# A change to a kernel

A Trainium2 kernel in raw Bass. Each change is traced through the code before it is run; then its result is given, and at the end why.

## The inputs

From the reference program:

~~~python
D_MODEL = 1024
BATCH = 1
SEQ = 512
DEPTH = 2
DEC_BATCH = 1
DEC_SEQ = 32
PAST_LEN = 1024
CHUNK = 64
Q_BLOCK = 128
D_PLE = 256
SB_HEADS = 8
SB_HEAD_DIM = 64
MLA_HEADS = 8
MLA_NOPE = 64
MLA_ROPE = 32
MLA_V = 64
KV_LORA = 128
D_FF = 2816
CONV_W = 3
ROPE_THETA = 10000.0
EPS = 1e-6
SB_W = SB_HEADS * SB_HEAD_DIM
MLA_QW = MLA_HEADS * (MLA_NOPE + MLA_ROPE)
MLA_OW = MLA_HEADS * MLA_V
IN_COLS = 3 * SB_W + MLA_QW + KV_LORA + MLA_ROPE + 2 * D_MODEL
SPLIT_POINTS = (SB_W, 2 * SB_W, 3 * SB_W, 3 * SB_W + MLA_QW, 3 * SB_W + MLA_QW + KV_LORA,
                3 * SB_W + MLA_QW + KV_LORA + MLA_ROPE, 3 * SB_W + MLA_QW + KV_LORA + MLA_ROPE + D_MODEL)
SB_SCALE = SB_HEAD_DIM ** -0.5
MLA_SCALE = (MLA_NOPE + MLA_ROPE) ** -0.5
kernel_name = 'stickbreak_mla_convffn_stream_step'
~~~

The reference program's inputs, by name, type and shape:

~~~text
x_prompt: float32 [1, 512, 1024]
x_sample: float32 [1, 32, 1024]
p_prompt: float32 [2, 1, 512, 256]
p_sample: float32 [2, 1, 32, 256]
cache_sb_k: float32 [2, 1, 1024, 8, 64]
cache_sb_v: float32 [2, 1, 1024, 8, 64]
cache_mla_ckv: float32 [2, 1, 1024, 128]
cache_mla_krope: float32 [2, 1, 1024, 32]
state_ffn_conv: float32 [2, 1, 2, 5632]
w_in: float32 [2, 1024, 4512]
ckv_gain: float32 [2, 128]
w_uk: float32 [2, 128, 8, 64]
w_uv: float32 [2, 128, 8, 64]
w_proj_sb: float32 [2, 512, 1024]
w_proj_mla: float32 [2, 512, 1024]
w_out: float32 [2, 1024, 1024]
g_pre_mix: float32 [2, 1024]
g_post_mix: float32 [2, 1024]
g_pre_ffn: float32 [2, 1024]
g_post_ffn: float32 [2, 1024]
w_up: float32 [2, 1024, 5632]
conv_w: float32 [2, 3, 5632]
conv_b: float32 [2, 5632]
w_down: float32 [2, 2816, 1024]
w_ple_gate: float32 [2, 1024, 1024]
w_ple_proj: float32 [2, 256, 1024]
~~~

## The kernel

This version passes the check below. Parts that the changes do not touch are left out, as marked.

~~~python
from contextlib import ExitStack
import concourse.bass as bass
import numpy as np
from concourse import mybir
F32 = mybir.dt.float32
F32R = mybir.dt.float32r
BF16 = mybir.dt.bfloat16
ALU = mybir.AluOpType
ACT = mybir.ActivationFunctionType
P = 128
DEPTH = 2
D = 1024
KT = D // P
SEQ, DEC, PAST = 512, 32, 1024
T = SEQ + DEC
HT = T // 2
# ... lines 17 to 22 left out
DFF = 2816
FT = DFF // P
PLE = 256
EPS = 1e-6
SB_SCALE = SD ** -0.5
MLA_SCALE = (NOPE + ROPE) ** -0.5
# ... lines 29 to 32 left out
RAW_SLOTS, W_SLOTS = 2, 3
RW = 24448
# ... lines 35 to 38 left out
def _up(i):
    return [c for j in range(_F0[i], _F0[i + 1]) for c in (("upg", j), ("upv", j))]
def _down(i):
    return [("down", i, j) for j in range(KT)]
FFN = _up(0) + _up(1) + _down(0) + _up(2) + _down(1) + _down(2)
CHUNKS += FFN + [(n, j) for j in range(KT) for n in ("pleg", "plep")]
CHUNK_AT = {c: n for n, c in enumerate(CHUNKS)}
STREAM = [("c", 0), ("kr", 0), ("q", 0), ("k", 0), ("v", 0), ("v", 1), ("q", 1), ("k", 1), ("ukuv", 0), ("qr", 0),
          ("v", 2), ("q", 2), ("k", 2), ("qr", 1), ("K", 0), ("K", 1), ("v", 3), ("V", 0), ("V", 1), ("q", 3), ("k", 3),
          ("qn", 0), ("ga", 0), ("gb", 0), ("qn", 1), ("K", 2), ("K", 3), ("ga", 1), ("V", 2), ("V", 3), ("gb", 1),
          ("qn", 2), ("qn", 3), ("ga", 2), ("gb", 2), ("ga", 3), ("CR", 0), ("CR", 1), ("CT", 0), ("CT", 1), ("gb", 3),
          ("proj", 0), ("CC", 0), ("proj", 1)]
MIXES = [("yb", 0), ("yb", 1), ("ga", 4), ("gb", 4), ("ya", 2), ("yb", 2), ("ga", 5), ("gb", 5), ("ya", 3), ("yb", 3),
# ... lines 52 to 58 stand in the diff
CACHES = [c for c in STREAM if c[0] in ("K", "V", "CC")]
LOADS = [sum(KT // 2 if STREAM[m][0] == "v" else 1 for m in range(n % RAW_SLOTS, n + 1, RAW_SLOTS)) for n in range(len(STREAM))]
def chunk_floats(c):
    if c[0] == "down":
# ... lines 63 to 66 left out
V_GPM, V_GQM, V_GPF, V_GQF = 0, KT, 2 * KT, 3 * KT
V_CW = 4 * KT
V_CB = V_CW + 3 * 2 * FT
V_CG = V_CB + 2 * FT
V_ST = V_CG + 1
NV = V_ST + 2 * 2 * FT + 1
C_ONES, C_ID = 0, P
# ... lines 74 to 78 left out
def build(nc, x_in, p_in, wstream, vec, kc, vc, cct, cc, krc, consts, trig,
          y_out, k_out, v_out, c_out, kr_out, conv_out):
    top = ExitStack()
    with top:
        def sb(name, shape, dt=F32, stack=top):
            return stack.enter_context(nc.sbuf_tensor(name, shape, dt))
        ps = top.enter_context(nc.psum_tensor("ps", [P, 8, 512], F32))
        xT = sb("xT", [P, KT, T])
        con = sb("con", [P, 2 * P])
        ones = con[:, C_ONES:C_ONES + P]
        ident = con[:, C_ID:C_ID + P]
        masks = sb("masks", [P, 5, P], BF16)
        epsb = sb("epsb", [P, 1])
        ident_b = masks[:, 0]
# ... lines 93 to 99 stand in the diff
        mix = sb("mix", [P, 6, T + 4])
        rstd = sb("rstd", [P, T])
        acc = sb("acc", [P, T])
        vv = sb("vv", [P, NV])
# ... lines 104 to 108 left out
        fT = A[:, :].rearrange("p (k t) -> p k t", t=T)
        xf = xT[:, :].rearrange("p k t -> p (k t)")
        def carve(buf, off, *dims):
            n = int(np.prod(dims))
            assert off + n <= buf.shape[1], (off, n)
            ap = buf[:, off:off + n]
            if len(dims) == 1:
                return ap
            names = "abcde"[:len(dims)]
            s = {names[i]: dims[i] for i in range(1, len(dims))}
            return ap.rearrange(f"p ({' '.join(names)}) -> p {' '.join(names)}", **s)
# ... lines 120 to 142 left out
        qr_smp = reg(b5, 2, 2, P)
        ql_smp = reg(b5 + 4 * P, 2, MH, DEC)
        ctok = reg(b5 + 4 * P + 2 * MH * DEC, 2, P)
        ukuv = reg(b5 + 6 * P + 2 * MH * DEC, 2, CW)
# ... lines 147 to 152 stand in the diff
        cr_s = [ukT, reg(b4, 2, PAST // 2)]
        SW = PAST + DEC
        bt = carve(xf, 0, 2, SW)
        om = carve(xf, 2 * SW, 2, SW + 1)
        o_tok = carve(rstd, 0, 2, 2 * P)
        rsum, negmax, top3 = small[:, 0:4], small[:, 4:8], small[:, 8:11]
        cos, sin = mix[:, 0, 0:T], mix[:, 1, 0:T]
        sq = [mix[:, 2, 0:T], mix[:, 3, 0:T]]
        tmp = [mix[:, 4, 0:T], mix[:, 5, 0:T]]
# ... lines 162 to 168 stand in the diff
            i, n = t[1] % 4, t[0] == "gb"
            if i < 2:
                return mix[:, 2 * n + i, 0:T]
            o = 2 * SW + (2 * (i - 2) + n) * T
            return xf[:, o:o + T]
        def halves(ap):
            return ap.rearrange("p (h n) -> p h n", h=2)
# ... lines 176 to 191 left out
        with ExitStack() as st:
            pre = {n: st.enter_context(nc.semaphore(n)) for n in
# ... lines 194 to 213 left out
            def _(act):
# ... lines 215 to 222 left out
                nc.scalar.activation(halves(rstd[:]), ps[:, 0:2, 0:HT], ACT.Ln, bias=epsb[:],
                                     scale=1.0 / D).then_inc(pre["logs"], 1)
# ... lines 225 to 270 left out
        EVENTS = []
        def whole(*tiles):
            for t in tiles:
                EVENTS.append(("open", t))
                EVENTS.append(("done", t))
# ... lines 276 to 282 left out
        for s in range(STEPS):
# ... lines 284 to 288 left out
            whole(*after(s))
            some(fills(s))
        whole(("ya", 0), ("ol", 0))
        EVENTS.append(("open", ("ya", 1)))
# ... lines 293 to 310 stand in the diff
                    last[i] = t
# ... lines 312 to 318 stand in the diff
            return ps[:, BANKS[t][i]]
        def both(t, n):
            i, j = BANKS[t]
# ... lines 322 to 330 stand in the diff
        for t in PT:
            act_upto.append(act_upto[-1] + readers(t)[0])
            dve_upto.append(dve_upto[-1] + readers(t)[1])
        def aread(t):
            return act_upto[AT[t] + 1]
        def dread(t):
            return dve_upto[AT[t] + 1]
        def last_tile(c):
            if c[0] == "proj":
                return ("yb", c[1])
            return c
# ... lines 342 to 354 stand in the diff
            raw_in = [st.enter_context(nc.semaphore(f"raw_in{i}")) for i in range(RAW_SLOTS)]
            block = st.enter_context(nc.Block())
            @block.sync
            def _(sp_):
# ... lines 359 to 372 left out
                def load_to(n):
                    while state[0] < n:
# ... lines 375 to 377 left out
                        if i >= RAW_SLOTS:
                            sp_.wait_ge(S["w_lo"], i - RAW_SLOTS + 1)
# ... lines 380 to 385 left out
                        else:
                            if c[0] in ("K", "V"):
                                dst = dst.rearrange("p (b n) -> p b n", b=CB if c[0] == "K" else CB // 2)
                            sp_.dma_start(dst, source(c)).then_inc(raw_in[i % RAW_SLOTS], 16)
                        state[0] += 1
                x_dram = y_out.rearrange("(k p) t -> p k t", p=P)
                sp_.dma_start(vv[:], vec[layer]).then_inc(S["vec_in"], 16)
                load_to(RAW_SLOTS)
                sp_.dma_start(mix[:, 0:2, 0:T], trig.rearrange("p (a t) -> p a t", a=2)).then_inc(S["trig_in"], 16)
                sp_.wait_ge(S["norm_done"], KT)
                sp_.dma_start(x_dram, xT[:]).then_inc(S["x_st"], 16)
                load_to(ST_AT[("out", 3)])
# ... lines 398 to 407 stand in the diff
            @block.gpsimd
            def _(pool):
                PINNED = {("ukuv", 0): ukuv, ("CT", 0): ct_s[0], ("CT", 1): ct_s[1], ("CR", 0): cr_s[0], ("CR", 1): cr_s[1]}
                for c, ch in enumerate(STREAM):
# ... lines 412 to 414 left out
                    if ch == ("CR", 0):
                        pool.wait_ge(S["p_done"], AT[("kv", PAIRS - 1)] + 1)
                    elif ch == ("CR", 1):
                        pool.wait_ge(S["p_done"], AT[("sv", 1)] + 1)
                    elif ch[0] == "CT":
                        pool.wait_ge(S["z_done"], start("m", PAIRS - 1))
                        pool.wait_ge(S["p_done"], AT[("ql", PAIRS - 2)] + 1)
                    elif ch not in PINNED and RING_AT[ch] >= W_SLOTS:
                        old = RING[RING_AT[ch] - W_SLOTS]
                        if old in CACHES:
                            pool.wait_ge(S["cache_used"], CACHES.index(old) + 1)
                        else:
                            pool.wait_ge(S["p_done"], AT[last_tile(old)] + 1)
                    nc.gpsimd.tensor_copy(dst[:, 0, 0:w], raw[:, c % RAW_SLOTS, 0:w]).then_inc(S["w_hi"], 1)
# ... lines 429 to 439 stand in the diff
                def tile(t):
                    act.wait_ge(S["p_done"], AT[t] + 1)
                    return ptile(t)
                def rsqrt(t, n):
                    z = tile(t)
# ... lines 445 to 459 stand in the diff
                    z = tile(t)
                    n = t[1]
                    if t[0] == "q":
                        for r in range(2):
# ... lines 464 to 466 left out
                        ac(halves(qk[:, n % 2, 0, 0]), z, ACT.Copy, scale=SB_SCALE).then_inc(S["act_read"], 1)
                    else:
                        if n > 0:
                            act.wait_ge(S["k_st"], 16 * n)
                        ac(halves(kraw), z, ACT.Copy).then_inc(S["k_raw"], 1)
                        ac(k_tail[:, 0, n], z[:, 1, HT - DEC:HT], ACT.Copy)
                        ac(halves(qk[:, n % 2, 1, 0]), z, ACT.Copy).then_inc(S["act_read"], 1)
                        act.wait_ge(S["k_raw"], n + 1)
                        act.dma_start(k_out[layer, n * P:(n + 1) * P], kraw).then_inc(S["k_st"], 16)
                def c_tile():
                    z = tile(("c", 0))
                    ac(halves(craw), z, ACT.Copy).then_inc(S["c_raw"], 1)
                    ac(halves(sq[0]), z, ACT.Square).then_inc(S["act_read"], 1)
# ... lines 480 to 602 left out
                def exponents(s):
# ... lines 604 to 607 left out
                    if br == "M":
                        ac(bt[:, i, PAST:SW], bank(tail(s))[:, 0:DEC], ACT.Exp, bias=negmax[:, 2 * i:2 * i + 1],
                           scale=MLA_SCALE, accum_out=rsum[:, 2 * i + 1:2 * i + 2])
                        ac(wide(bt[:, i, 0:PAST]), z_view(s, 512), ACT.Exp, bias=negmax[:, 2 * i:2 * i + 1],
                           scale=MLA_SCALE, accum_out=rsum[:, 2 * i:2 * i + 1]).then_inc(S["e_done"], 1)
                        return
                    for r in range(2):
                        ins = ac(pr_view(s, w)[:, r], z_view(s, w)[:, r], ACT.Exp, bias=negmax[:, 2 * i + r:2 * i + r + 1],
                                 scale=MLA_SCALE, accum_out=rsum[:, 2 * i + r:2 * i + r + 1])
# ... lines 617 to 667 left out
                def sigmoid_late(t):
                    act.wait_ge(S["act_read"], aread(t))
                    ac(gate_at(t), gate_at(t), ACT.Sigmoid).then_inc(S["sig0"], 1)
                nc.scalar.preload_act_table_set("sigmoid_and_others")
                sigmoid_late(LATE[0])
                act.wait_ge(S["p_done"], AT[("ol", 0)] + 1)
                ac(ol_s[:, 0], bank(("ol", 0))[:, 0:2 * P], ACT.Copy).then_inc(S["act_read"], 1)
                sigmoid_late(LATE[1])
                act.wait_ge(S["p_done"], AT[("uvs", 0)] + 1)
# ... lines 677 to 684 left out
                for n, j in MIXES:
                    if n == "yb":
                        act.wait_ge(S["mi_raw"], j + 1)
                        ac(mixin[:, 0, j], tmp[0], ACT.Copy).then_inc(S["mi_hi"], 1)
# ... lines 689 to 725 stand in the diff
                       bias=vv[:, V_CB + f:V_CB + f + 1]).then_inc(S["conv0"], 1)
                def g_place(j):
                    i = 0 if j < _F0[1] else 1 if j < _F0[2] else 2
                    return i, g_s[i % 2], j - _F0[i]
                def g_high(j):
                    act.wait_ge(S["g_raw"], j + 1)
                    i, g, k = g_place(j)
                    if i == 2:
                        act.wait_ge(S["p_done"], AT[("down", 0, KT - 1)] + 1)
                    ac(g[:, 0, k], gt, ACT.Copy).then_inc(S["g_hi"], 1)
                act.wait_ge(S["zeroed"], 3)
                for part in (0, 1, "d0", 2, "d1", "d2"):
                    if part in (0, 1, 2):
                        for j in range(_F0[part], _F0[part + 1]):
                            u_tile(("upg", j))
                            if j > _F0[part]:
                                g_high(j - 1)
                            u_tile(("upv", j))
                            act.wait_ge(S["conv2"], 2 * j + 1)
                            ac(gel, uc[0], ACT.Gelu_apprx_tanh).then_inc(S["gelu_done"], 1)
                        g_high(j)
                    elif part == "d0":
                        for j in range(KT):
                            z = tile(("down", 0, j))
                            ac(halves(fT[:, j]), z, ACT.Copy).then_inc(S["act_read"], 1)
# ... lines 751 to 778 stand in the diff
                act.wait_ge(S["c_st"], 16)
                act.wait_ge(S["kr_st"], 16)
                act.wait_ge(S["rstd_done"], 5)
            @block.vector
            def _(dve):
                v = nc.vector
                steps = [0]
                def link(ins):
                    steps[0] += 1
                    ins.then_inc(S["dve_step"], 1)
                    dve.wait_ge(S["dve_step"], steps[0])
                def lo(dst, src, hi, sem, scale=1.0):
# ... lines 791 to 805 stand in the diff
                    for j in range(KT + 1):
                        if j < KT:
                            if j >= 2:
                                dve.wait_ge(S["xn_lo"], n0 + j - 1)
                            v.scalar_tensor_tensor(tmp[j % 2], xT[:, j], vv[:, gain + j:gain + j + 1], rstd[:],
                                                   ALU.mult, ALU.mult).then_inc(S["norm_done"], 1)
                        if j > 0:
                            dve.wait_ge(S["xn_hi"], n0 + j)
                            lo(xn[:, 1, j - 1], tmp[(j - 1) % 2], xn[:, 0, j - 1], "xn_lo")
                v.memset(q_smp.bitcast(F32), 0.0).then_inc(S["zeroed"], 1)
                v.memset(qr_smp.bitcast(F32), 0.0).then_inc(S["zeroed"], 1)
                dve.wait_ge(S["vec_in"], 16)
                normed(0, V_GPM, None)
                def qk_tile(t):
                    n = t[1]
                    dve.wait_ge(S["act_read"], aread(t))
# ... lines 822 to 861 left out
                    lo(halves(qn[:, t[1] % 2, 1]), ptile(t), halves(qn[:, t[1] % 2, 0]), "dve_read")
# ... lines 863 to 1006 left out
                    v.tensor_tensor(halves(g), ptile(t), halves(g), ALU.mult).then_inc(S["dve_read"], 1)
                def gated_b(j):
# ... lines 1009 to 1013 left out
                    v.tensor_tensor(halves(tmp[1]), ptile(t), halves(gate_at(("gb", j))), ALU.mult).then_inc(S["dve_read"], 1)
                    dve.wait_ge(S["dve_read"], dread(t))
                    if j > 0:
                        dve.wait_ge(S["mi_lo"], j)
                    v.tensor_tensor(tmp[0], tmp[1], gate_at(("ga", j)), ALU.add).then_inc(S["mi_raw"], 1)
                    dve.wait_ge(S["mi_hi"], j + 1)
                    lo(mixin[:, 1, j], tmp[0], mixin[:, 0, j], "mi_lo")
                gated_a(0)
                dve.wait_ge(S["act_read"], aread(("ol", 0)))
                lo(ol_s[:, 1], bank(("ol", 0))[:, 0:2 * P], ol_s[:, 0], "dve_read")
                dve.wait_ge(S["act_read"], aread(("uvs", 0)))
                z = bank(("uvs", 0))
                for r in range(2):
                    lo(o_ml[64 * r:64 * r + 64, 1, :, SEQ:T],
                       z[64 * r:64 * r + 64, 0:MH * DEC]
                       .rearrange("p (t c) -> p t c", t=PAIRS)[:, :, DEC * r:DEC * r + DEC],
                       o_ml[64 * r:64 * r + 64, 0, :, SEQ:T], "dve_read" if r else None)
                gated_a(1)
                for n, j in MIXES:
                    if n == "ya":
# ... lines 1034 to 1066 stand in the diff
                    dve.wait_ge(S["conv0"], n + 1)
                    link(v.scalar_tensor_tensor(uc[w], uext[w][:, 1:T + 3], vv[:, V_CW + 2 * FT + f:V_CW + 2 * FT + f + 1],
                                                uc[w], ALU.mult, ALU.add))
                    v.scalar_tensor_tensor(uc[w], uext[w][:, 2:T + 4], vv[:, V_CW + 4 * FT + f:V_CW + 4 * FT + f + 1],
                                           uc[w], ALU.mult, ALU.add).then_inc(S["conv2"], 1)
# ... lines 1072 to 1083 stand in the diff
                            v.tensor_tensor(gt[:, 0:SEQ], gel[:, 0:SEQ], uc[1][:, 0:SEQ], ALU.mult)
                            v.tensor_tensor(gt[:, SEQ:T], gel[:, SEQ + 2:T + 2], uc[1][:, SEQ + 2:T + 2],
                                            ALU.mult).then_inc(S["g_raw"], 1)
                        g_low(part, _F0[part + 1] - 1)
                    elif part != "d0":
                        i = int(part[1])
                        for j in range(KT):
                            t = ("down", i, j)
                            if i == 1:
                                dve.wait_ge(S["act_read"], aread(("down", 0, j)))
                            else:
                                dve.wait_ge(S["dve_read"], dread(("down", 1, j)))
# ... lines 1096 to 1120 stand in the diff
                def banks_free(t):
                    ra = max([aread(o) for o in BEFORE[t]], default=0)
                    rd = max([dread(o) for o in BEFORE[t]], default=0)
                    if ra:
                        pe.wait_ge(S["act_read"], ra)
                    if rd:
                        pe.wait_ge(S["dve_read"], rd)
                def project(t, chunk, rhs, nk, k0=0, ready=None, ks=None):
                    ks = range(nk) if ks is None else ks
                    if ks[0] == 0:
                        banks_free(t)
                        pe.wait_ge(S["w_lo"], ST_AT[chunk] + 1)
                    w = wsp[:, RING_AT[chunk] % W_SLOTS]
                    z = ptile(t)
                    for k in ks:
                        if ready is not None:
                            pe.wait_ge(S[ready[0]], ready[1] + k + 1)
                        for x, y in PARTS:
                            for h in range(2):
                                mm = pe.matmul(z[:, h], w[:, x, (k0 + k) * P:(k0 + k + 1) * P],
                                               rhs[:, y, k, h * HT:(h + 1) * HT],
                                               start=(k == 0 and (x, y) == (0, 0)), stop=(k == nk - 1 and x == 1))
                    if ks[-1] == nk - 1:
                        mm.then_inc(S["p_done"], 1)
# ... lines 1145 to 1150 stand in the diff
                    for h in range(2):
                        mm = pe.matmul(z[:, h], ones, src[:, h * HT:(h + 1) * HT], start=True, stop=True)
                    mm.then_inc(S["p_done"], 1)
                def sb_scores(n):
# ... lines 1155 to 1161 left out
                    if qb == 0:
                        pe.wait_ge(S["dve_read"], dread(("k", t)))
# ... lines 1164 to 1167 left out
                    for r in range(2):
                        mm = pe.matmul(ps[:, ZB + 2 * (n % 2) + r, qb * P:w], masks[:, 1], ident_b, start=False, stop=True,
                                       skip_group_check=True)
# ... lines 1171 to 1268 left out
                def ql_tile(t):
                    banks_free(t)
                    pe.wait_ge(S["dve_read"], dread(("qn", t[1])))
                    for i, (x, y) in enumerate(PARTS):
                        for r in range(2):
                            mm = pe.matmul(bank(t, r)[:, 0:DEC], ukuv[64 * r:64 * r + 64, x, t[1] * P:(t[1] + 1) * P],
                                           qn[64 * r:64 * r + 64, t[1] % 2, y, SEQ:T], start=(i == 0), stop=(i == 2),
                                           skip_group_check=True)
# ... lines 1277 to 1377 left out
                mm.then_inc(S["p_done"], 1)
                project(("ya", 1), ("proj", 1), o_sb, PAIRS, ks=range(0, 2))
                banks_free(("uvs", 0))
                pe.wait_ge(S["dve_read"], dread(("ol", 0)))
# ... lines 1382 to 1386 left out
                mm.then_inc(S["p_done"], 1)
                project(("ya", 1), ("proj", 1), o_sb, PAIRS, ks=range(2, 4))
                for n, j in MIXES:
                    if n == "ya":
                        project((n, j), ("proj", j), o_sb, PAIRS)
                    elif n == "yb":
                        if j == 0:
                            pe.wait_ge(S["dve_read"], dread(("uvs", 0)))
                        project((n, j), ("proj", j), o_ml, PAIRS, PAIRS)
                    else:
# ... lines 1397 to 1429 stand in the diff
                for sem in sems[i::4]:
                    engine.sem_clear(sem)
            nc.all_engine_barrier()
        with ExitStack() as st:
# ... lines 1434 to 1436 left out
            def _(sp_):
                sp_.dma_start(y_out.rearrange("(k p) t -> p k t", p=P), xT[:]).then_inc(y_st, 16)
                sp_.wait_ge(y_st, 16)
# ... lines 1440 to 1460 left out
def _stream(w):
# ... lines 1462 to 1465 left out
    def tiles(cols):
# ... lines 1467 to 1506 left out
def kernel(**inputs):
# ... lines 1508 to 1537 left out
    for name, x in ins.items():
        x = np.ascontiguousarray(x)
        arrays[f"in_{name}"] = x
        args.append(nc.dram_tensor(f"in_{name}", x.shape, mybir.dt.from_np(x.dtype), kind="ExternalInput").ap())
    for name, shape in outs.items():
        args.append(nc.dram_tensor(f"out_{name}", shape, F32, kind="ExternalOutput").ap())
# ... lines 1544 to 1549 left out
    kr = r["out_kr_out"].transpose(0, 2, 1)[:, None]
    cv = r["out_conv_out"].transpose(0, 3, 2, 1).reshape(DEPTH, 1, 4, 2 * DFF)
    halves = []
    for lo, hi in ((0, SEQ), (SEQ, T)):
# ... lines 1554 to 1558 left out
~~~

## The check

Each version is built for the chip and then run in the instruction-level simulator with its race detector on. The run must end, and the outputs must be finite and agree with the reference within bounds. A version can fail by a data race, a semaphore race, a deadlock, NaN or inf, wrong values, a read of memory that it has not written, or a refusal by the build. The simulator fills memory that was never written with NaN and refuses most reads of bytes that still belong to an earlier tile. The race detector takes semaphore waits and drains, with what follows from them, as order. Queue order serves between TensorE's matmuls and transposes, except in the row-tile case below; on another engine it does not order a compute instruction's write after an earlier compute instruction's read, whatever the distance. It also counts as data races, when nothing orders them, two engines on one PSUM bank and 32-partition quadrant, reads included; two matmuls from different row tiles of one tiling mode into one bank and quadrant; and two Pool instructions in which different Q7 cores both read or both write the same 16 partitions, the cores being counted from each operand's start partition. A wait on an engine's compute instruction covers its earlier compute instructions. Most reads of SBUF or PSUM bytes last written under another tensor's name are refused, padding included.

## Change 1, to the kernel above

~~~diff
--- before.py
+++ after.py
@@ -52,7 +52,8 @@
          ("ga", 6), ("gb", 6), ("ya", 4), ("yb", 4), ("ga", 7), ("gb", 7), ("ya", 5), ("yb", 5), ("ya", 6), ("yb", 6),
          ("ya", 7), ("yb", 7)]
 STREAM += [("proj", j) if n == "ya" else (n, j) for n, j in MIXES if n != "yb"]
-STREAM += [("out", j) for j in range(KT)] + FFN + [c for j in range(KT) for c in (("pleg", j), ("plep", j))]
+STREAM += [("out", j) for j in range(KT)] + [("plep", j) for j in range(KT // 2)] + FFN
+STREAM += [("plep", j) for j in range(KT // 2, KT)] + [("pleg", j) for j in range(KT)]
 ST_AT = {c: n for n, c in enumerate(STREAM)}
 RING = [c for c in STREAM if c[0] not in ("ukuv", "CT", "CR")]
 RING_AT = {c: n for n, c in enumerate(RING)}
@@ -93,7 +94,9 @@
         raw = sb("raw", [P, RAW_SLOTS, CW])
         wsp = sb("wsp", [P, W_SLOTS, 2, CW], F32R)
         xn = sb("xn", [P, 2, KT, T], F32R)
-        R = sb("R", [P, RW], F32R)
+        with ExitStack() as shared:
+            R = sb("R", [P, RW], F32R, shared)
+        RF = sb("RF", [P, RW])
         with ExitStack() as shared:
             Ar = sb("Ar", [P, KT * T], F32R, shared)
         A = sb("A", [P, KT * T])
@@ -147,6 +150,7 @@
         mixin = reg(b + 2 * PAIRS * T, 2, KT, T)
         g_s = [reg(0, 2, 8, T), reg(16 * T, 2, 8, T)]
         p_s = reg(32 * T, 2, 2, T)
+        ple = carve(RF, 36 * T, KT, T)
         qn = carve(Ar, 0, 2, 2, T)
         qr = carve(Ar, 4 * T, 2, 2, T)
         ct_s = [carve(Ar, 0, 2, PAST // 2), reg(b2, 2, PAST // 2)]
@@ -162,7 +166,7 @@
         kraw, vraw = sq
         craw, rope = acc[:, :], tmp
         uext = [mix[:, 0], mix[:, 1]]
-        uc = [mix[:, 2, 0:T + 2], mix[:, 3, 0:T + 2]]
+        uc = [ps[:, b:b + 2].rearrange("p b n -> p (b n)")[:, 0:T + 2] for b in (4, 6)]
         gel = mix[:, 4, 0:T + 2]
         gt = mix[:, 5, 0:T]
         def gate_at(t):
@@ -293,18 +297,25 @@
         whole(("uvs", 0))
         EVENTS.append(("done", ("ya", 1)))
         whole(*MIXES)
-        whole(*[("out", j) for j in range(KT)], ("nm", 1), ("nm", 2))
-        whole(*FFN, ("nm", 3))
-        for j in range(KT):
-            whole(("pleg", j), ("plep", j))
-        whole(("nm", 0))
+        whole(*[("out", j) for j in range(KT)], ("plep", 0), ("nm", 1), ("plep", 1), ("plep", 2), ("plep", 3))
+        for t in FFN[0:2]:
+            EVENTS.append(("open", t))
+        for t in FFN[0:2]:
+            EVENTS.append(("done", t))
+        whole(("nm", 2), *FFN[2:], ("plep", 4), ("nm", 3), ("plep", 5), ("plep", 6), ("plep", 7))
+        for j in range(3):
+            EVENTS.append(("open", ("pleg", j)))
+        for j in range(3):
+            EVENTS.append(("done", ("pleg", j)))
+        whole(*[("pleg", j) for j in range(3, KT)], ("nm", 0))
+        UPPER = {("nm", 2): (4, 5), ("pleg", 2): (4, 5)}
         PT, BANKS, BEFORE = [], {}, {}
         held, freed, last = set(), [0, 1, 2, 3], {}
         for kind, t in EVENTS:
             if kind == "open":
                 n = 1 if t[0] in ("ct", "ot", "uvs", "sv", "ol") or t[0][0:2] in ("pv", "zt") else 2
                 homes = [(i,) for i in freed] if n == 1 else sorted([(0, 1), (2, 3)], key=lambda w: max(map(freed.index, w)))
-                BANKS[t] = [w for w in homes if not held & set(w)][0]
+                BANKS[t] = UPPER[t] if t in UPPER else [w for w in homes if not held & set(w)][0]
                 BEFORE[t] = [last[i] for i in BANKS[t] if i in last]
                 held.update(BANKS[t])
                 for i in BANKS[t]:
@@ -312,7 +323,7 @@
             else:
                 PT.append(t)
                 held.difference_update(BANKS[t])
-                freed = [i for i in freed if i not in BANKS[t]] + list(BANKS[t])
+                freed = [i for i in freed if i not in BANKS[t]] + [i for i in BANKS[t] if i in freed]
         AT = {t: n for n, t in enumerate(PT)}
         assert len(AT) == len(PT)
         def bank(t, i=0):
@@ -322,9 +333,9 @@
             return ps[:, i:j + 1, 0:n]
         def ptile(t):
             return both(t, HT)
-        ACT_ONLY = {"c", "kr", "qr", "v", "cn", "ukt", "sv", "nm", "ga", "gb", "out", "upg", "upv", "pleg"}
+        ACT_ONLY = {"c", "kr", "qr", "v", "cn", "ukt", "sv", "nm", "ga", "gb", "out", "plep"}
         def readers(t):
-            if t[0] in ("ya", "yb", "plep") or (t[0] == "down" and t[1] > 0):
+            if t[0] in ("ya", "yb", "upg", "upv") or (t[0] == "down" and t[1] > 0):
                 return 0, 1
             return (1, 0) if t[0] in ACT_ONLY or t[0] == "down" else (1, 1)
         act_upto, dve_upto = [0], [0]
@@ -342,13 +353,13 @@
         LATE = [t for s in range(NS, STEPS) for t, i in fills(s) if i == 3 and t[0] in ("ga", "gb")]
         ROPES = {("kr", 0): 0, ("qr", 0): 1, ("qr", 1): 2}
         names = ("w_hi w_lo p_done act_read dve_read vec_in trig_in act_step dve_step "
-                 "sq_done acc_done rstd_done norm_done xn_hi xn_lo r_mul x_even x_odd x_new sq2_done sq2_sum zeroed "
+                 "sq_done acc_done rstd_done norm_done xn_hi xn_lo r_mul x_add sq2_done sq2_sum zeroed "
                  "v_raw v_st k_raw k_st "
                  "z_done w_done b_done r_done a_done at_tr at_hi at_lo "
                  "ones_set cache_used "
                  "x_st x_back c_raw c_ready c_hi c_lo c_st rope_done rope_hi rope_lo kr_st "
                  "m_neg e_done p_scaled sig0 "
-                 "mi_raw mi_hi mi_lo f_raw conv0 conv2 gelu_done g_raw g_hi g_lo "
+                 "mi_raw mi_hi mi_lo conv0 tail_done conv2 gelu_done g_raw g_hi g_lo "
                  "p_in p_hi p_lo conv_st").split()
         with nc.Fori(0, DEPTH) as layer, ExitStack() as st:
             S = {n: st.enter_context(nc.semaphore(n)) for n in names}
@@ -398,10 +409,9 @@
                 sp_.wait_ge(S["mi_raw"], KT)
                 sp_.wait_ge(S["x_st"], 16)
                 sp_.dma_start(xT[:], x_dram).then_inc(S["x_back"], 16)
+                sp_.dma_start(mix[:, 0:2, 0:T], p_in[layer].rearrange("(k p) t -> p k t", p=P)).then_inc(S["p_in"], 16)
                 load_to(ST_AT[("down", len(FFN_PARTS) - 1, 2)])
-                sp_.wait_ge(S["conv2"], 2 * FT)
-                sp_.dma_start(mix[:, 0:2, 0:T], p_in[layer].rearrange("(k p) t -> p k t", p=P)).then_inc(S["p_in"], 16)
-                sp_.wait_ge(S["act_read"], aread(("upv", FT - 1)))
+                sp_.wait_ge(S["tail_done"], 2 * FT)
                 sp_.dma_start(conv_out[layer], ctail[:]).then_inc(S["conv_st"], 16)
                 load_to(len(STREAM))
                 sp_.wait_ge(S["conv_st"], 16)
@@ -429,11 +439,6 @@
                     pool.wait_ge(S["w_hi"], c + 1)
                     nc.gpsimd.tensor_tensor(dst[:, 1, 0:w], raw[:, c % RAW_SLOTS, 0:w], dst[:, 0, 0:w].bitcast(F32),
                                             ALU.subtract).then_inc(S["w_lo"], 1)
-                    if ch in (("upg", 1), ("pleg", 1)):
-                        n0 = 0 if ch[0] == "upg" else KT
-                        for j in range(1, KT, 2):
-                            pool.wait_ge(S["r_mul"], n0 + j + 1)
-                            nc.gpsimd.tensor_tensor(xT[:, j], xT[:, j], tmp[1], ALU.add).then_inc(S["x_odd"], 1)
             @block.scalar
             def _(act):
                 ac = nc.scalar.activation
@@ -445,15 +450,17 @@
                     ac(halves(rstd[:]), z, ACT.Ln, bias=epsb[:], scale=1.0 / n).then_inc(S["act_read"], 1)
                     act.wait_ge(S["act_read"], aread(t))
                     ac(rstd[:], rstd[:], ACT.Exp, scale=-0.5).then_inc(S["rstd_done"], 1)
-                def square(n, src, sem="sq_done"):
-                    if n >= 2:
-                        act.wait_ge(S["acc_done"], n - 1)
-                    ac(sq[n % 2] if src.ndim == 2 else halves(sq[n % 2]), src, ACT.Square).then_inc(S[sem], 1)
+                def square(norm, j, src):
+                    n = (KT - 1) * norm + j - 1
+                    if n > 0:
+                        act.wait_ge(S["acc_done"], n)
+                    ac(sq[j % 2] if src.ndim == 2 else halves(sq[j % 2]), src, ACT.Square).then_inc(S["sq_done"], 1)
                 def xn_hi(n0, j, src):
                     act.wait_ge(S["norm_done"], n0 + j + 1)
                     ac(xn[:, 0, j], src, ACT.Copy).then_inc(S["xn_hi"], 1)
-                def x_ready(n0, j):
-                    act.wait_ge(S["x_odd" if j % 2 else "x_even"], (n0 + j) // 2 + 1)
+                def ple_tile(j):
+                    z = tile(("plep", j))
+                    ac(halves(ple[:, j]), z, ACT.Copy).then_inc(S["act_read"], 1)
                 for j in range(KT):
                     xn_hi(0, j, tmp[j % 2])
                 def qk_tile(t):
@@ -689,37 +696,38 @@
                     elif n in ("ga", "gb"):
                         act.wait_ge(S["mi_raw"], j - 3)
                         gate((n, j), ACT.Sigmoid)
+                nc.scalar.preload_act_table_set("natural_log_exp_and_others")
                 for j in range(KT):
                     z = tile(("out", j))
-                    ac(halves(fT[:, j]), z, ACT.Copy).then_inc(S["f_raw"], 1)
                     if j == 0:
                         act.wait_ge(S["dve_read"], dread(("yb", KT - 1)))
-                    square(j, z, "act_read")
-                nc.scalar.preload_act_table_set("natural_log_exp_and_others")
+                    square(0, j, z)
+                    ac(halves(fT[:, j]), z, ACT.Copy).then_inc(S["act_read"], 1)
+                    if j in (4, 5):
+                        act.wait_ge(S["p_in"], 16)
+                        ac(p_s[:, 0, j - 4], mix[:, j - 4, 0:T], ACT.Copy).then_inc(S["p_hi"], 1)
+                ple_tile(0)
                 rsqrt(("nm", 1), D)
+                ple_tile(1)
                 for j in range(KT):
-                    x_ready(0, j)
+                    act.wait_ge(S["x_add"], j + 1)
+                    ac(xn[:, 0, j], xT[:, j], ACT.Copy, scale=vv[:, V_GPF + j:V_GPF + j + 1]).then_inc(S["xn_hi"], 1)
                     if j >= 2:
                         act.wait_ge(S["sq2_sum"], j - 1)
                     ac(sq[j % 2], xT[:, j], ACT.Square).then_inc(S["sq2_done"], 1)
+                    if j in (0, 1):
+                        ple_tile(j + 2)
                 rsqrt(("nm", 2), D)
-                for j in range(KT):
-                    xn_hi(KT, j, tmp[j % 2])
                 def u_tile(t):
                     v, j = t[0] == "upv", t[1]
                     f, n = j + FT * v, 2 * j + v
-                    z = tile(t)
                     e = uext[v]
-                    if j > 0:
-                        act.wait_ge(S["conv2"], n - 1)
-                    ac(e[:, 2:2 + HT], z[:, 0], ACT.Copy)
-                    ac(e[:, 2 + HT:2 + SEQ], z[:, 1, 0:SEQ - HT], ACT.Copy)
-                    ac(e[:, 4 + SEQ:4 + T], z[:, 1, SEQ - HT:HT], ACT.Copy)
-                    ac(e[:, 2 + SEQ:4 + SEQ], vv[:, V_ST + 2 * f:V_ST + 2 * f + 2], ACT.Copy)
+                    act.wait_ge(S["dve_read"], dread(t))
+                    ac(e[:, 2 + SEQ:4 + SEQ], vv[:, V_ST + 2 * f:V_ST + 2 * f + 2], ACT.Copy).then_inc(S["act_step"], 1)
+                    at_end = mix[:, 0:6].rearrange("p a b -> p (a b)")[:, (T + 4) * v + SEQ:(T + 4) * v + SEQ + 4 + 2 * DEC]
                     ac(ctail[:, f].rearrange("p (a b) -> p a b", a=2),
-                       bank(t, 1)[:, SEQ - HT - 2:SEQ - HT - 2 + 2 * DEC].rearrange("p (a b) -> p a b", a=2)[:, :, 0:2],
-                       ACT.Copy).then_inc(S["act_read"], 1)
-                    act.wait_ge(S["act_read"], aread(t))
+                       at_end.rearrange("p (a b) -> p a b", a=2)[:, :, 0:2], ACT.Copy).then_inc(S["tail_done"], 1)
+                    act.wait_ge(S["act_step"], n + 1)
                     if v and j > 0:
                         act.wait_ge(S["g_raw"], j)
                     ac(uc[v], e[:, 0:T + 2], ACT.Identity, scale=vv[:, V_CW + f:V_CW + f + 1],
@@ -751,28 +759,26 @@
                     elif part == "d2":
                         for j in range(KT):
                             act.wait_ge(S["dve_read"], dread(("down", 2, j)))
-                            square(KT + j, fT[:, j])
+                            square(1, j, fT[:, j])
                 nc.scalar.preload_act_table_set("natural_log_exp_and_others")
-                act.wait_ge(S["p_in"], 16)
-                for k in range(PLE // P):
-                    ac(p_s[:, 0, k], mix[:, k, 0:T], ACT.Copy).then_inc(S["p_hi"], 1)
+                ple_tile(4)
                 rsqrt(("nm", 3), D)
+                ple_tile(5)
                 for j in range(KT):
-                    x_ready(KT, j)
+                    act.wait_ge(S["x_add"], KT + j + 1)
                     ac(xn[:, 0, j], xT[:, j], ACT.Copy).then_inc(S["xn_hi"], 1)
+                    if j in (0, 2):
+                        ple_tile(6 + j // 2)
+                nc.scalar.preload_act_table_set("sigmoid_and_others")
                 for j in range(KT):
                     z = tile(("pleg", j))
-                    if j >= 2:
-                        act.wait_ge(S["dve_read"], dread(("plep", j - 2)))
-                    if j == 0:
-                        act.wait_ge(S["p_lo"], PLE // P)
-                    ac(halves(mix[:, j % 2, 0:T]), z, ACT.Sigmoid).then_inc(S["act_read"], 1)
+                    ac(z, z, ACT.Sigmoid).then_inc(S["act_read"], 1)
                     if j > 0:
-                        act.wait_ge(S["x_new"], j)
-                        square(2 * KT + j - 1, xT[:, j - 1])
+                        act.wait_ge(S["dve_read"], dread(("pleg", j - 1)))
+                        square(2, j - 1, xT[:, j - 1])
                 nc.scalar.preload_act_table_set("natural_log_exp_and_others")
-                act.wait_ge(S["x_new"], KT)
-                square(3 * KT - 1, xT[:, KT - 1])
+                act.wait_ge(S["dve_read"], dread(("pleg", KT - 1)))
+                square(2, KT - 1, xT[:, KT - 1])
                 rsqrt(("nm", 0), D)
                 act.wait_ge(S["v_st"], 32 * PAIRS)
                 act.wait_ge(S["k_st"], 16 * PAIRS)
@@ -791,15 +797,16 @@
                     ins = v.scalar_tensor_tensor(dst, src, scale, hi.bitcast(F32), ALU.mult, ALU.subtract)
                     if sem is not None:
                         ins.then_inc(S[sem], 1)
-                def add_squares(n, sem, count):
-                    dve.wait_ge(S[sem], count)
+                def add_squares(norm, j):
+                    dve.wait_ge(S["sq_done"], KT * norm + j + 1)
+                    n = (KT - 1) * norm + j
                     if n == 0:
                         dve.wait_ge(S["c_st"], 16)
-                    if n % KT == 0:
-                        v.tensor_copy(acc[:], sq[n % 2]).then_inc(S["acc_done"], 1)
+                    if j == 0:
+                        v.tensor_copy(acc[:], sq[0]).then_inc(S["acc_done"], 1)
                     else:
                         dve.wait_ge(S["acc_done"], n)
-                        v.tensor_tensor(acc[:], acc[:], sq[n % 2], ALU.add).then_inc(S["acc_done"], 1)
+                        v.tensor_tensor(acc[:], acc[:], sq[j % 2], ALU.add).then_inc(S["acc_done"], 1)
                 def normed(n0, gain, which):
                     if which is not None:
                         dve.wait_ge(S["rstd_done"], which)
@@ -1034,33 +1041,44 @@
                         gated_a(j)
                     elif n == "yb":
                         gated_b(j)
-                for j in range(KT):
-                    add_squares(j, "act_read", aread(("out", j)))
-                def residual(gain, which, n0, lows):
+                for j in range(KT - 1):
+                    add_squares(0, j)
+                    if j in (5, 6):
+                        dve.wait_ge(S["p_hi"], j - 4)
+                        lo(p_s[:, 1, j - 5], mix[:, j - 5, 0:T], p_s[:, 0, j - 5], "p_lo")
+                dve.wait_ge(S["p_lo"], PLE // P)
+                v.memset(mix[:, 0:2, 0:2], 0.0).then_inc(S["zeroed"], 1)
+                def residual(gain, which, n0, last, then):
                     def low(j):
                         dve.wait_ge(S["xn_hi"], n0 + KT + j + 1)
-                        lo(xn[:, 1, j], xT[:, j], xn[:, 0, j], "xn_lo")
+                        if then is None:
+                            lo(xn[:, 1, j], xT[:, j], xn[:, 0, j], "xn_lo")
+                        else:
+                            lo(xn[:, 1, j], xT[:, j], xn[:, 0, j], "xn_lo", vv[:, then + j:then + j + 1])
                     dve.wait_ge(S["rstd_done"], which)
                     dve.wait_ge(S["x_back"], 16)
-                    for j in range(0, KT, 2):
+                    dve.wait_ge(S["act_read" if last[0] == "out" else "dve_read"], (aread if last[0] == "out" else dread)(last))
+                    for j in range(KT):
+                        if j >= 2:
+                            dve.wait_ge(S["x_add"], n0 + j - 1)
+                        v.scalar_tensor_tensor(tmp[j % 2], fT[:, j], vv[:, gain + j:gain + j + 1], rstd[:],
+                                               ALU.mult, ALU.mult).then_inc(S["r_mul"], 1)
+                        dve.wait_ge(S["r_mul"], n0 + j + 1)
+                        v.tensor_tensor(xT[:, j], xT[:, j], tmp[j % 2], ALU.add).then_inc(S["x_add"], 1)
                         if j > 0:
-                            dve.wait_ge(S["x_even"], (n0 + j) // 2)
-                            dve.wait_ge(S["x_odd"], (n0 + j) // 2)
-                        for i in (j, j + 1):
-                            v.scalar_tensor_tensor(tmp[i % 2], fT[:, i], vv[:, gain + i:gain + i + 1], rstd[:],
-                                                   ALU.mult, ALU.mult).then_inc(S["r_mul"], 1)
-                        dve.wait_ge(S["r_mul"], n0 + j + 1)
-                        v.tensor_tensor(xT[:, j], xT[:, j], tmp[0], ALU.add).then_inc(S["x_even"], 1)
-                        if lows:
-                            if j > 0:
-                                low(j - 1)
-                            low(j)
-                    if lows:
-                        low(KT - 1)
-                dve.wait_ge(S["f_raw"], KT)
-                residual(V_GQM, 2, 0, False)
-                v.memset(mix[:, 0:2, 0:2], 0.0).then_inc(S["zeroed"], 1)
-                normed(KT, V_GPF, 3)
+                            low(j - 1)
+                    low(KT - 1)
+                residual(V_GQM, 2, 0, ("out", KT - 1), V_GPF)
+                def u_tile(t):
+                    w, n = t[0] == "upv", 2 * t[1] + (t[0] == "upv")
+                    e, z = uext[w], ptile(t)
+                    dve.wait_ge(S["p_done"], AT[t] + 1)
+                    if n >= 2:
+                        dve.wait_ge(S["conv2"], n - 1)
+                        dve.wait_ge(S["tail_done"], n - 1)
+                    v.tensor_tensor(e[:, 2:2 + HT], z[:, 0], rstd[:, 0:HT], ALU.mult)
+                    v.tensor_tensor(e[:, 2 + HT:2 + SEQ], z[:, 1, 0:SEQ - HT], rstd[:, HT:SEQ], ALU.mult)
+                    v.tensor_tensor(e[:, 4 + SEQ:4 + T], z[:, 1, SEQ - HT:HT], rstd[:, SEQ:T], ALU.mult).then_inc(S["dve_read"], 1)
                 def taps(t):
                     w, j = t[0] == "upv", t[1]
                     f, n = j + FT * w, 2 * j + w
@@ -1072,12 +1090,15 @@
                 def g_low(part, j):
                     dve.wait_ge(S["g_hi"], j + 1)
                     lo(g_s[part % 2][:, 1, j - _F0[part]], gt, g_s[part % 2][:, 0, j - _F0[part]], "g_lo")
+                dve.wait_ge(S["rstd_done"], 3)
                 for part in (0, 1, "d0", 2, "d1", "d2"):
                     if part in (0, 1, 2):
                         for j in range(_F0[part], _F0[part + 1]):
-                            taps(("upg", j))
+                            u_tile(("upg", j))
                             if j > _F0[part]:
                                 g_low(part, j - 1)
+                            taps(("upg", j))
+                            u_tile(("upv", j))
                             taps(("upv", j))
                             dve.wait_ge(S["gelu_done"], j + 1)
                             dve.wait_ge(S["conv2"], 2 * j + 2)
@@ -1096,25 +1117,15 @@
                             dve.wait_ge(S["p_done"], AT[t] + 1)
                             v.tensor_tensor(halves(fT[:, j]), ptile(t), halves(fT[:, j]), ALU.add).then_inc(S["dve_read"], 1)
                             if i == 2 and j > 0:
-                                add_squares(KT + j - 1, "sq_done", j)
-                add_squares(2 * KT - 1, "sq_done", KT)
-                for k in range(PLE // P):
-                    dve.wait_ge(S["p_hi"], k + 1)
-                    lo(p_s[:, 1, k], mix[:, k, 0:T], p_s[:, 0, k], "p_lo")
-                residual(V_GQF, 4, KT, True)
+                                add_squares(1, j - 1)
+                residual(V_GQF, 4, KT, ("down", 2, KT - 1), None)
                 for j in range(KT):
-                    dve.wait_ge(S["act_read"], aread(("pleg", j)))
-                    dve.wait_ge(S["p_done"], AT[("plep", j)] + 1)
-                    if j >= 2:
-                        dve.wait_ge(S["x_new"], j - 1)
-                    v.tensor_tensor(halves(tmp[j % 2]), ptile(("plep", j)), halves(mix[:, j % 2, 0:T]),
-                                    ALU.mult).then_inc(S["dve_read"], 1)
-                    dve.wait_ge(S["dve_read"], dread(("plep", j)))
-                    v.tensor_tensor(xT[:, j], xT[:, j], tmp[j % 2], ALU.add).then_inc(S["x_new"], 1)
-                    if j >= 2:
-                        add_squares(2 * KT + j - 2, "sq_done", KT + j - 1)
-                for j in (KT - 2, KT - 1):
-                    add_squares(2 * KT + j, "sq_done", KT + j + 1)
+                    z = ptile(("pleg", j))
+                    dve.wait_ge(S["act_read"], max(aread(("pleg", j)), aread(("plep", j))))
+                    link(v.tensor_tensor(z, z, halves(ple[:, j]), ALU.mult))
+                    v.tensor_tensor(halves(xT[:, j]), z, halves(xT[:, j]), ALU.add).then_inc(S["dve_read"], 1)
+                    if j >= 1:
+                        add_squares(2, j - 1)
             @block.tensor
             def _(pe):
                 PARTS = ((0, 0), (0, 1), (1, 0))
@@ -1145,6 +1156,33 @@
                 def quarters(plan):
                     for t, i in plan:
                         project(t, t, xn, KT, ks=range(2 * i, 2 * i + 2))
+                def squares_sum(norm, t):
+                    banks_free(t)
+                    z = ptile(t)
+                    pe.wait_ge(S["acc_done"], (KT - 1) * (norm + 1))
+                    for h in range(2):
+                        pe.matmul(z[:, h], ones, acc[:, h * HT:(h + 1) * HT], start=True, stop=False)
+                    pe.wait_ge(S["sq_done"], KT * (norm + 1))
+                    for h in range(2):
+                        mm = pe.matmul(z[:, h], ones, sq[1][:, h * HT:(h + 1) * HT], start=False, stop=True)
+                    mm.then_inc(S["p_done"], 1)
+                def together(tiles, ready, extra=None):
+                    for t in tiles:
+                        banks_free(t)
+                        pe.wait_ge(S["w_lo"], ST_AT[t] + 1)
+                    for k in range(KT):
+                        pe.wait_ge(S["xn_lo"], ready + k + 1)
+                        for t in tiles:
+                            w, z = wsp[:, RING_AT[t] % W_SLOTS], ptile(t)
+                            for x, y in PARTS:
+                                for h in range(2):
+                                    mm = pe.matmul(z[:, h], w[:, x, k * P:(k + 1) * P], xn[:, y, k, h * HT:(h + 1) * HT],
+                                                   start=(k == 0 and (x, y) == (0, 0)), stop=(k == KT - 1 and x == 1),
+                                                   skip_group_check=True)
+                            if k == KT - 1:
+                                mm.then_inc(S["p_done"], 1)
+                        if extra is not None:
+                            extra(k)
                 def sums(t, src):
                     banks_free(t)
                     z = ptile(t)
@@ -1397,33 +1435,36 @@
                         project((n, j), (n, j), xn, KT)
                 for j in range(KT):
                     project(("out", j), ("out", j), mixin, KT, ready=("mi_lo", 0) if j == 0 else None)
-                pe.wait_ge(S["acc_done"], KT)
-                sums(("nm", 1), acc)
-                banks_free(("nm", 2))
-                z = ptile(("nm", 2))
-                for j in range(KT):
+                pe.wait_ge(S["p_lo"], PLE // P)
+                project(("plep", 0), ("plep", 0), p_s, PLE // P)
+                squares_sum(0, ("nm", 1))
+                for j in range(1, 4):
+                    project(("plep", j), ("plep", j), p_s, PLE // P)
+                def square_sum(j):
+                    z = ptile(("nm", 2))
                     pe.wait_ge(S["sq2_done"], j + 1)
                     for h in range(2):
-                        mm = pe.matmul(z[:, h], ones, sq[j % 2][:, h * HT:(h + 1) * HT], start=(j == 0), stop=(j == KT - 1))
+                        mm = pe.matmul(z[:, h], ones, sq[j % 2][:, h * HT:(h + 1) * HT], start=(j == 0), stop=(j == KT - 1),
+                                       skip_group_check=True)
                     mm.then_inc(S["sq2_sum" if j < KT - 1 else "p_done"], 1)
+                together(FFN[0:2], KT, square_sum)
                 for part in (0, 1, "d0", 2, "d1", "d2"):
                     if part in (0, 1, 2):
-                        for t in _up(part):
-                            project(t, t, xn, KT, ready=("xn_lo", KT) if t == ("upg", 0) else None)
+                        for t in _up(part)[2 if part == 0 else 0:]:
+                            project(t, t, xn, KT)
                     else:
                         i = int(part[1])
                         for j in range(KT):
                             project(("down", i, j), ("down", i, j), g_s[i % 2], FFN_PARTS[i],
                                     ready=("g_lo", _F0[i]) if j == 0 else None)
-                pe.wait_ge(S["acc_done"], 2 * KT)
-                sums(("nm", 3), acc)
-                for j in range(KT):
-                    project(("pleg", j), ("pleg", j), xn, KT, ready=("xn_lo", 2 * KT) if j == 0 else None)
-                    if j == 0:
-                        pe.wait_ge(S["p_lo"], PLE // P)
+                project(("plep", 4), ("plep", 4), p_s, PLE // P)
+                squares_sum(1, ("nm", 3))
+                for j in range(5, KT):
                     project(("plep", j), ("plep", j), p_s, PLE // P)
-                pe.wait_ge(S["acc_done"], 3 * KT)
-                sums(("nm", 0), acc)
+                together([("pleg", j) for j in range(3)], 2 * KT)
+                for j in range(3, KT):
+                    project(("pleg", j), ("pleg", j), xn, KT)
+                squares_sum(2, ("nm", 0))
             st.close()
             sems = list(S.values()) + raw_in
             for i, engine in enumerate((nc.gpsimd, nc.vector, nc.scalar, nc.sync)):
~~~

### Trace

1. The diff, hunk by hunk.
- STREAM: plep 0..3 move before FFN; plep 4..7, then pleg 0..7, follow it.
- RF: an F32 tensor at R's address; `ple` is RF 36T..44T.
- `uc` moves to PSUM banks 4-5 and 6-7.
- EVENTS, UPPER, freed: new tile order; nm2 and pleg2 sit in banks 4,5.
- Readers: up tiles become DVE only, plep ACT only, pleg both.
- Semaphores: x_add and tail_done come in; x_even, x_odd, x_new, f_raw leave.
- Sync: p_in is loaded early; conv_out waits on tail_done. Pool loses its xT adds.
- ACT: square numbering, ple_tile, early p_s, act_step in u_tile, in-place sigmoid.
- DVE: add_squares, residual, u_tile, pleg arithmetic.
- PE: squares_sum, together, new order.

2. Does ple fit? T=544, so 44T=23936, against RW=24448. R is released before RF is allocated, so they share bytes. ple is written by ple_tile under RF and read by DVE under RF. p_s ends at 36T, where ple starts. ple_tile(0) waits for plep0, which follows every out matmul on PE, so old readers are finished.

3. Does PE order match the stream? PE takes out 0..7, plep 0..3, upg0/upv0, the rest of FFN, plep 4..7, pleg. That is STREAM order. Three open pleg tiles use three ring slots; their loads need plep5, 6 and 7 done, which come earlier. No cycle.

4. Does completion order match PT? In together at k=7, p_done rises for upg0, then upv0, then extra(7) raises it for nm2; PT has the same order. ACT's act_read order is out 0..7, plep0, nm1, plep1, 2, 3, nm2, then down 0, plep4, nm3, plep5, 6, 7, pleg, nm0. PT restricted to ACT readers agrees.

5. Bank assignment. Banks 4,5 are never in `freed`, and the new filter keeps them out. After out7, plep0, nm1, plep1, 2, 3, upg0, upv0 alternate pairs. The list before pleg is plep7 last, so pleg0 and pleg1 take the two lower pairs and pleg2 takes 4,5. pleg2's BEFORE names only nm2, yet uc[0] lived there. Its matmuls wait `xn_lo` at 17, raised by DVE long after its last uc use; DVE had also waited gelu_done 22. Ordered.

6. Could together deadlock? It first needs plep3's ACT read (bank pair of upv0). ACT does that at j=1, which needs x_add 2 only; sq2_sum is first waited at j=2 and needs extra(0), hence xn_lo 9. DVE's low(0) follows x_add 2 and needs xn_hi 9, already issued by ACT at j=0. At j=7 ACT needs sq2_sum 6, given by extra(5). It advances.

7. Square counts. Norm 0: DVE raises acc_done to 7; PE waits 7 and sq_done 8. ACT j=2 waits acc_done 1, j=7 waits 6: exactly the prior user of that buffer. Norm 1 j=0 waits only 6 although sq[0] of j=6 is consumed at 7; rsqrt(nm1) had waited PE, which waited 7, and the sq2 matmuls are covered by nm2. Norm 1 j=7 waits 13, which is j=5. Norm 2 ends at 21 and sq_done 24; the last square waits 20. All agree. Overwriting acc at norms 1 and 2 follows rstd_done 2 and 4, after the matmul read.

8. p_in. The DMA into mix 0,1 waits mi_raw 8, after the last gate reads. ACT copies at out 4, 5; DVE waits p_hi 1 then 2 at j=5, 6, and then p_lo 2, before the memset of columns 0:2. Both readers are covered, and u_tile's later writes too.

9. Could the early p_s write hit mixin? At out 4 ACT writes R 32T..34T, while PE may still read mixin for out 5..7. mixin begins at `b + 2 * PAIRS * T` and takes 16T. The definition of b is left out, so whether it ends at or below 32T cannot be settled. This stays a risk, not a finding.

10. FFN first trips. j=0: DVE scales z by rstd into e[2:514] and e[516:548], raises dve_read; ACT writes e[514:516], memset gave e[0:2]. The tail reads columns 512,513 and 546,547: the last two tokens of each stream, inside the 548 row. conv0 goes to PSUM; taps have one PSUM input, uc, and an SBUF e, so the rule of the Trainium skill's PSUM page on two PSUM inputs is kept. conv0's act_step wait is n+1; no printed line increments act_step earlier, but ACT lines are left out.

11. FFN middle trip, j=5. Does ACT overwrite uc[0] after its own Gelu(4) read? It waits dve_read of upg5, issued by DVE after gelu_done 5. uc[1] is guarded by g_raw 5. e reuse: n=10 waits conv2 9 and tail_done 9, tile 8's counts, and conv0 was waited before conv2. Overwriting gt follows conv2 12, covering g_low(4). Last trip: n=43 gives tail_done 44, which sync waits.

12. Bank conflicts in FFN. ACT's Gelu reads banks 4,5 while DVE taps run on 6,7. No overlap.

13. Residual. tmp reuse waits x_add n0+j-1; the add waits r_mul; low waits xn_hi at 9+j or 17+j, and xn_lo reaches 16 and 24, as together expects. The gain-scaled xn with rstd applied after the product is the same value, and the conv states remain unscaled. `ACT.Copy` with a [P,1] scale matches the affine form the Trainium skill's ScalarE page gives.

14. pleg. sigmoid(z) in place, DVE multiplies by ple with link between, adds into xT, raises dve_read. The wait on act_read covers plep j. ACT's square of xT[j-1] waits that count. PE reuses a pair after both readers. nm0 follows pleg7, with counts as in step 7.

15. No printed line fails. The riskiest access is ACT and DVE using uc in PSUM, closed by the dve_read wait in ACT's u_tile together with gelu_done. The unseen value of b (a data race if mixin passes 32T) and unseen act_step uses remain. The forecast is a pass.

Verdict before the run: it passes the check (chance of passing: 70 in 100).

### Result

The version passed the check. It also gave the right result on a Trainium2 chip.

## Why change 1 passed

A near version failed with a data race:

~~~text
RaceCondition: Single-core race (core 0)
WRITE(mix) without proper synchronization with prior op READ(mix) which is DVE instruction #360, but this WRITE is only synchronized with DVE instructions through #357.
Prior Instruction I-3714 : DVE TensorScalarPtr wait:S[p_hi]>=2 out=[dt.float32r@R_set+19040:[[24448, 128], [1, 544]]] in=[dt.float32@mix_set+548:[[3288, 128], [1, 544]], 1, dt.float32@R_set+17952:[[24448, 128], [1, 544]]] op0=AluOpType.mult reverse0=False op1=AluOpType.subtract reverse1=False apply_transpose=False is_tensor_scalar_addr=False is_scalar_tensor_tensor=True is_tensor_tensor_scan=False negate_second_output=False  update:S[p_lo]++1
[cut]
~~~

From that version to this one:

~~~diff
--- before.py
+++ after.py
@@ -1047,4 +1047,5 @@
                         dve.wait_ge(S["p_hi"], j - 4)
                         lo(p_s[:, 1, j - 5], mix[:, j - 5, 0:T], p_s[:, 0, j - 5], "p_lo")
+                dve.wait_ge(S["p_lo"], PLE // P)
                 v.memset(mix[:, 0:2, 0:2], 0.0).then_inc(S["zeroed"], 1)
                 def residual(gain, which, n0, last, then):
~~~

The easiest place to break is the reuse of `mix[:, 0:2]` on the Vector engine. The PLE low parts are read from there by `lo(p_s[:, 1, j - 5], mix[:, j - 5, 0:T], ...)` at j = 5 and 6. Right after that, `v.memset(mix[:, 0:2, 0:2], 0.0)` writes the first columns of both rows.

Both are DVE instructions, but the check's stated rule is that queue order outside TensorE does not order a compute instruction's write after an earlier compute instruction's read. The line that orders them is `dve.wait_ge(S["p_lo"], PLE // P)`: it waits for 2, and each of the two `lo` calls adds one.

The near version differs only by lacking this wait. Its message names the read #360, with `mix_set+548` (row 1, since a row is T + 4 = 548), `S[p_hi]>=2` and `S[p_lo]++1`: the second `lo`. The writer is cut off, but the printed lines leave only the memset: every later write to these rows follows `rstd_done` 2, hence PE's own wait on `p_lo`. "Through #357" fits `add_squares(0, 6)`, whose `acc_done` wait of 6 covers only the add at j = 5. So the first `lo`, which follows that add, was likely uncovered too. With the wait at 2, both reads are finished.

The trace in hindsight. The forecast was right. Step 8 decided it: it names the DMA, both readers, "then p_lo 2, before the memset", which is the line that the near version lacks. Step 15 ranks `uc` in PSUM as riskiest instead; that access is sound as traced in steps 11 and 12. Recounted: 44T = 23936, xn_hi 9 + j and 17 + j, acc_done 7, 14 and 21, the last square's wait of 20, and tail_done 44 all hold. No step's conclusion is false; step 9 has one slip, since at out 4 ACT writes only 32T..33T, and 33T..34T at out 5. Steps 9 and 10 rested on left-out lines: the value of b and other uses of act_step. The passing run settles both doubts for this build, since an overlap with `mixin`, or an `act_step` wait met too early and so not covering ACT's write of e, would have been reported.

To carry over. When a change stages data in a buffer that a later instruction of the same Vector queue overwrites, look for a wait on the last reader's own completion count or on that of a later compute instruction of its engine, or for a drain, before the write. A wait that covers only earlier instructions leaves a race in this check.
